# A change to a kernel

A Trainium2 kernel in raw Bass. Each change is traced through the code before it is run; then its result is given, and at the end why.

## The inputs

From the reference program:

~~~python
D_MODEL = 1024
BATCH = 1
SEQ = 1024
DEPTH = 1
D_CONV_A = D_MODEL
D_CONV_B = D_MODEL
K_SHORT = 3
K_CONF = 31
D_IN = 3 * D_CONV_A + 2 * D_CONV_B + 2 * D_MODEL
N_GROUPS = 4
EXPERTS_PER_GROUP = 8
N_EXPERTS = N_GROUPS * EXPERTS_PER_GROUP
TOP_K = 2
D_EXPERT = D_MODEL // 2
BLOCK_ROWS = 128
RMS_EPS = 1e-6
LN_EPS = 1e-5
kernel_name = "hybrid_shortconv_conformer_hmoe_block"
_drawn_inputs = setup_inputs
def setup_inputs(seed: int = 0) -> dict:
    key = jax.random.key(seed)
    ks = jax.random.split(key, 24)
    D, L = D_MODEL, DEPTH
    def nrm(k, shape, scale):
        return jax.random.normal(k, shape, jnp.float32) * scale
    return {
        "x": nrm(ks[0], (BATCH, SEQ, D), 1.0),
        "c": nrm(ks[1], (BATCH, D), 1.0),
        "w_ada": nrm(ks[2], (L, D, 6 * D), 0.5 * D ** -0.5),
        "b_ada": nrm(ks[3], (L, 6 * D), 0.02),
        "g_norm1": 1.0 + nrm(ks[4], (L, D), 0.05),
        "w_in": nrm(ks[5], (L, D, D_IN), D ** -0.5),
        "conv_a": nrm(ks[6], (L, K_SHORT, D_CONV_A), K_SHORT ** -0.5),
        "w_a_out": nrm(ks[7], (L, D_CONV_A, D), D_CONV_A ** -0.5),
        "conv_b": nrm(ks[8], (L, K_CONF, D_CONV_B), K_CONF ** -0.5),
        "b_conv_b": nrm(ks[9], (L, D_CONV_B), 0.02),
        "ln_conv_g": 1.0 + nrm(ks[10], (L, D_CONV_B), 0.05),
        "ln_conv_b": nrm(ks[11], (L, D_CONV_B), 0.02),
        "w_b_out": nrm(ks[12], (L, D_CONV_B, D), D_CONV_B ** -0.5),
        "w_o": nrm(ks[13], (L, D, D), D ** -0.5),
        "g_norm2": 1.0 + nrm(ks[14], (L, D), 0.05),
        "w_router_g": nrm(ks[15], (L, D, N_GROUPS), D ** -0.5),
        "b_router_g": nrm(ks[16], (L, N_GROUPS), 0.01),
        "w_router_e": nrm(ks[17], (L, D, N_EXPERTS), D ** -0.5),
        "b_router_e": nrm(ks[18], (L, N_EXPERTS), 0.01),
        "w_gate": nrm(ks[19], (L, N_EXPERTS, D, D_EXPERT), D ** -0.5),
        "w_up": nrm(ks[20], (L, N_EXPERTS, D, D_EXPERT), D ** -0.5),
        "w_down": nrm(ks[21], (L, N_EXPERTS, D_EXPERT, D), D_EXPERT ** -0.5),
        "g_final": 1.0 + nrm(ks[22], (D,), 0.05),
    }
def setup_inputs(seed=0):
    import zlib
    import numpy as np
    out = dict(_drawn_inputs(seed))
    spreads = {}
    factors = {'b_conv_b': 8.0,
     'ln_conv_g': 6.513,
     'ln_conv_b': 8.0,
     'g_norm2': 3.245,
     'b_router_g': 8.0,
     'b_router_e': 6.962}
    for name, (base, spread) in spreads.items():
        noise = np.random.default_rng([zlib.crc32(name.encode()), seed]).standard_normal(out[name].shape)
        drawn = base * np.exp(spread * noise) if base else spread * noise
        out[name] = __import__('jax').numpy.asarray(drawn.astype(out[name].dtype))
    for name, factor in factors.items():
        out[name] = (out[name] * factor).astype(out[name].dtype)
    return out
~~~

## The kernel

This version passes the check below. Parts that the changes do not touch are left out, as marked.

~~~python
from contextlib import ExitStack
import numpy as np
import concourse.bass as bass
from concourse import mybir
F32 = mybir.dt.float32
F32R = mybir.dt.float32r
I32 = mybir.dt.int32
ALU = mybir.AluOpType
ACT = mybir.ActivationFunctionType
AX_X = mybir.AxisListType.X
P = 128
RMS_EPS = 1e-6
LN_EPS = 1e-5
NEG = -3.0e38
KINDS = ["conf_gate", "conf_value", "short_c", "short_x", "short_b", "gate_a", "gate_b"]
W_IN_GROUP = {"short_b": 0, "short_c": 1, "short_x": 2, "conf_value": 3, "conf_gate": 4, "gate_a": 5, "gate_b": 6}
NK = len(KINDS)
W_SLOT = [0, 1, 2, 0, 1, 2, 1]
# ... lines 19 to 21 left out
PS_SLOT = [0, 1, 2, 3, 0, 1, 2]
ROW_CONV_A, ROW_BIAS_B, ROW_LN_G, ROW_LN_B, ROW_G1, ROW_SH, ROW_SC, ROW_C = 31, 34, 35, 36, 37, 38, 39, 40
N_ROWS = 41
CREDIT_SLAB = NK
CREDIT_ACT_EVAC = 4
CREDIT_DVE_EVAC = 3
# ... lines 28 to 31 left out
def slab_turn(n):
    j = n - 8 * NK
    slot = j % 3
    before = [8 * NK - 4, 8 * NK - 1, 8 * NK - 2][j] if j < 3 else n - 3
    return slot, 8 * W_PER_ROUND[slot] + j // 3, before
def encoder_block(nc, x, c, w_ada, b_ada, g_norm1, w_in, conv_a, w_a_out, conv_b, b_conv_b, ln_g, ln_b,
                  w_b_out, w_o, g_norm2, w_rg, b_rg, w_re, b_re, w_gate, w_up, w_down, g_final, out):
    S, D = x.shape
    KT = D // P
    NT = S // P
    H = S // 2
    KB, KA = conv_b.shape[0], conv_a.shape[0]
    PAD_B, PAD_A = KB // 2, KA // 2
# ... lines 45 to 47 left out
    F = w_gate.shape[2]
    FT = F // P
    PAIRS = 2 * S
    NBLK = PAIRS // P + NE
    NR = NG + NE
    assert D == S == 1024 and KT == 8 and NT == 8 and F == 512 and NBLK % 2 == 0
    with ExitStack() as ctx:
        base = (nc.sbuf_base + 63) // 64 * 64
        def at(name, offset, shape, dtype):
            return nc.alloc_sbuf_tensor_at(name, shape, dtype, offset=base + offset)
        T4 = 4 * D
        oA, oAl, oB, oBl = 0, 8 * T4, 16 * T4, 24 * T4
        oW = 32 * T4
        oS = oW + 9 * T4
        oR = oS + 4 * T4
        oM = oR + 4 * T4
        A_hi = at("A_hi", oA, [P, KT, S], F32R)
        A_lo = at("A_lo", oAl, [P, KT, S], F32R)
        B_hi = at("B_hi", oB, [P, KT, S], F32R)
        B_lo = at("B_lo", oBl, [P, KT, S], F32R)
        xn = at("xn", oB, [P, NT, D], F32)
        xnT = at("xnT", oAl, [P, KT, S], F32)
        conf = at("conf", oB, [P, KT * S], F32)
        conf_sq = at("conf_sq", oBl, [P, KT, S], F32)
        prow = at("prow", oBl, [P, D], F32)
        macc1 = at("macc1", oBl + T4, [P, 2, D], F32)
# ... lines 74 to 79 stand in the diff
        conv_acc_b = at("conv_acc_b", oBl + 4 * T4 + 32, [P, S], F32)
        gate_st = at("gate_st", oBl + 5 * T4 + 32, [P, 2, S], F32)
        w_raw = at("w_raw", oW, [P, 3, KT * P], F32)
        w_hi = at("w_hi", oW + 3 * T4, [P, 3, KT * P], F32R)
        w_lo = at("w_lo", oW + 6 * T4, [P, 3, KT * P], F32R)
        stream = at("stream", oS, [P, 4, D], F32)
        rows = at("rows", oR, [P, 4, D], F32)
# ... lines 87 to 95 left out
        s1 = at("s1", oM, [P, S], F32)
        s2 = small("s2", [P, S])
        ident = small("ident", [P, P])
        ones = small("ones", [P, P])
        mean_w = small("mean_w", [P, P])
        cols = small("cols", [P, KT, N_ROWS])
# ... lines 102 to 110 left out
        h2 = at("h2", oW + T4, [P, 2, D], F32)
        w_r = at("w_r", oW + 3 * T4, [P, KT, NR], F32)
        b_r = at("b_r", oW + 3 * T4 + 2048, [P, NR], F32)
        logits = at("logits", oW + 3 * T4 + 4096, [P, NT, NR], F32)
        tri = at("tri", oW + 3 * T4 + 8192, [P, P], F32)
        onesr = ones
        ro = [oW + 3 * T4 + 8192 + 512]
# ... lines 118 to 181 left out
        ps = ctx.enter_context(nc.psum_tensor("ps", [P, 4, S], F32))
# ... lines 183 to 189 left out
        def sem(name):
            return ctx.enter_context(nc.semaphore(name))
# ... lines 192 to 194 left out
        st_free = [sem(f"stream_free{i}") for i in range(4)]
        wr_full = [sem(f"w_raw_full{i}") for i in range(3)]
        w_hi_done, w_lo_done, pe_slab = sem("w_hi_done"), sem("w_lo_done"), sem("pe_slab")
        act_evac, dve_evac = sem("act_evac"), sem("dve_evac")
# ... lines 199 to 201 left out
        s_ssq, s_rstd, s_xn, s_xT, s_xTev = sem("ssq"), sem("rstd_x"), sem("xn_ready"), sem("xT_ps"), sem("xnT_ready")
        s_macc, s_modc, s_h, s_hhi, s_hlo = sem("macc1_ready"), sem("modc_ps"), sem("h_f32"), sem("h_hi"), sem("h_lo")
        sp_a, sp_g = sem("short_spilled"), [sem("gate_a_spilled"), sem("gate_b_spilled")]
        s_ahi, s_alo = sem("short_hi"), sem("short_lo")
        s_conf, s_mean, s_cent, s_sq, s_var = sem("conf_ready"), sem("mean_ps"), sem("centred"), sem("squared"), sem("var_ps")
        s_ln, s_lsig, s_sw, s_bhi, s_blo = sem("ln_t"), sem("ln_sig"), sem("swish"), sem("conf_hi"), sem("conf_lo")
# ... lines 208 to 225 left out
        ht_ps, ht_hi, ht_lo = sem("hT_ps"), sem("hT_hi_done"), sem("hT_lo_done")
        y_ev, y_st, h2_free, p_step, p_copy, moe_done = sem("y_evac"), sem("y_stored"), sem("h2_free"), sem("pool_step"), sem("pool_copy"), sem("moe_done")
        f_ssq, f_out, f_st = sem("f_ssq"), sem("f_out"), [sem(f"f_stored{i}") for i in range(4)]
        a_free, g_free, y_free = sem("short_free"), [sem("gate_a_free"), sem("gate_b_free")], sem("y_free")
        dve_held = sem("dve_held")
        x_full = [sem(f"x_full{i}") for i in range(NT)]
        s_a1, s_hp = sem("modulation_columns"), sem("h_f32_odd")
# ... lines 233 to 240 stand in the diff
        M_GA = M_A + KT
        M_GB = M_GA + KT
        M_G2 = M_GB + 2 * KT
        M_WO = M_G2 + 1
        M_XR = M_WO + KT
        def tile(m):
            return stream[:, m % 4, :]
        def load_tile(sp, m, src):
            if m >= 4:
                sp.wait_ge(st_free[m % 4], m // 4)
            sp.dma_start(tile(m), src).then_inc(st_full[m % 4], 16)
        def wait_tile(eng, m):
            eng.wait_ge(st_full[m % 4], 16 * (m // 4 + 1))
        def slab_in(kind, ch):
            col = W_IN_GROUP[kind] * D
            return w_in[:, bass.ds(ch * P + col, P)].rearrange("(k p) n -> p k n", p=P)
        def slab_out(n):
            j = n - NK * KT
# ... lines 259 to 262 left out
        def _(sp):
            def held(s, value):
                sp.wait_ge(s, value)
                sp.sem_inc(sp_step, 1)
            for src, r, n in ((conv_b, 0, KB), (conv_a, ROW_CONV_A, KA), (b_conv_b, ROW_BIAS_B, 1), (ln_g, ROW_LN_G, 1),
                              (ln_b, ROW_LN_B, 1), (g_norm1, ROW_G1, 1), (b_ada[0:2], ROW_SH, 2), (c, ROW_C, 1)):
                sp.dma_start(prow[r:r + n, :], src).then_inc(s_par, 16)
# ... lines 270 to 276 left out
            with sp.Fori(0, KT) as ch:
                for kind in range(NK):
                    s = W_SLOT[kind]
                    held(w_lo_done, ch * NK + (kind - W_BACK[kind] + 1 + CREDIT_SLAB))
                    sp.dma_start(raw3[:, s], slab_in(KINDS[kind], ch)).then_inc(wr_full[s], 16)
                    if kind in (0, 2, 4, 5):
                        q = (0, 2, 4, 5).index(kind)
                        held(st_free[q], ch + M_ADA2 // 4)
                        sp.dma_start(stream[:, q, :], w_ada[bass.ds(ch * P, P), (2 + q) * D:(3 + q) * D]).then_inc(st_full[q], 16)
            def load_slab(n):
                slot, _, before = slab_turn(n)
                sp.wait_ge(w_lo_done, before + 1 + CREDIT_SLAB)
                sp.dma_start(raw3[:, slot], slab_out(n)).then_inc(wr_full[slot], 16)
            n0 = NK * KT
# ... lines 291 to 309 left out
            for i in range(NT):
                load_tile(sp, M_XR + i, x[i * P:(i + 1) * P, :])
                if i == 0:
                    sp.wait_ge(pe_slab, n0 + 2 * KT + CREDIT_SLAB)
# ... lines 314 to 317 left out
            def load_gu(q, e):
                for part, w in ((0, w_gate), (1, w_up)):
                    dst = e_raw[:, q, part * D:(part + 1) * D].rearrange("p (k n) -> p k n", k=2)
                    src = w[bass.ds(e, 1), 2 * q * P:2 * (q + 1) * P, :].rearrange("a (p k) n -> p (a k) n", p=P)
                    sp.dma_start(dst, src).then_inc(e_full[q], 16)
            def load_down(q, e):
                src = w_down[bass.ds(e, 1), 2 * q * P:2 * (q + 1) * P, :].rearrange("a (k p) n -> p (a k) n", p=P)
                sp.dma_start(e_raw[:, 4 + q, :].rearrange("p (k n) -> p k n", k=2), src).then_inc(e_full[4 + q], 16)
# ... lines 326 to 338 left out
            with sp.Fori(0, NBLK) as b:
                with sp.If(b + 1 < n_blk):
# ... lines 341 to 345 left out
                    with sp.If(n_blk < b + 3):
                        for q in range(4):
                            sp.wait_ge(gu_lo, b * 4 + (4 + q + 1))
                            sp.sem_inc(e_full[q], 32)
                    e_down = expert_of(b + 1)
                    for q in range(2):
                        held(d_lo, b * 2 + (q + 1))
# ... lines 353 to 364 left out
        def _(pool):
            g = nc.gpsimd
            steps = [0]
            def step(ins):
                steps[0] += 1
                ins.then_inc(s_fill, 1)
                pool.wait_ge(s_fill, steps[0])
            def held(s, value):
                pool.wait_ge(s, value)
                pool.sem_inc(p_step, 1)
            g.memset(ones[:], 1.0)
            g.memset(mean_w[:], 1.0 / D)
            step(g.memset(ident[:], 0.0))
            step(g.affine_select(out=ident[:], in_=ident[:], compare_op=ALU.not_equal, fill=1.0, base=0,
                                 pattern=[[-1, P]], channel_multiplier=1))
            g.memset(rows[:], 0.0).then_inc(s_const, 1)
            pool.wait_ge(s_const, 1)
            pool.wait_ge(s_a1, 1)
            for k in range(1, KT, 2):
                if k >= 3:
# ... lines 385 to 391 stand in the diff
                    held(act_evac, ch * 4 + (3 + q + CREDIT_ACT_EVAC))
                    pool.dma_start(d_g[q][bass.ds(ch * P, P), :], gate_st[:, q, :]).then_inc(sp_g[q], 16)
# ... lines 394 to 399 stand in the diff
                pool.wait_ge(sp_ma, 16 * (j + 1))
                pool.sem_inc(st_free[(M_GA + j) % 4], 1)
            pool.wait_ge(pe_slab, NK * KT + 2 * KT + CREDIT_SLAB)
            pool.wait_ge(w_lo_done, NK * KT + 2 * KT + CREDIT_SLAB)
            step(g.affine_select(out=tri[:], in_=ones[:], compare_op=ALU.is_gt, fill=0.0, base=0,
                                 pattern=[[1, P]], channel_multiplier=-1))
# ... lines 406 to 414 left out
            pool.sem_inc(s_const, 1)
            for i in range(NT):
# ... lines 417 to 421 left out
                pool.sem_inc(st_free[(M_XR + i) % 4], 1)
                pool.wait_ge(sp_h2, 16 * (i + 1))
                pool.sem_inc(h2_free, 1)
# ... lines 425 to 427 left out
            def gather(slot, blk, n_copied):
                g.tensor_copy(g_idx[:, slot:slot + 1], idx_all[:, bass.ds(blk, 1)]).then_inc(p_copy, 1)
                held(p_copy, n_copied)
                g.indirect_dma_start(xg[:, slot, :], None, d_h2, bass.IndirectOffsetOnAxis(ap=g_idx[:, slot:slot + 1], axis=0),
                                     bounds_check=S - 1, oob_is_err=False).then_inc(xg_full[slot], 16)
            def scatter(rows_ap, idx_ap):
                g.indirect_dma_start(d_x1, bass.IndirectOffsetOnAxis(ap=idx_ap, axis=0), rows_ap, None,
                                     bounds_check=S - 1, oob_is_err=False, compute_op=ALU.add).then_inc(y_st, 16)
# ... lines 436 to 446 left out
            with pool.Fori(0, NBLK // 2 - 1) as pair:
                for s in range(2):
                    b = pair * 2 + (2 + s)
                    with pool.If(b < n_blk):
                        held(t_done, b + 1)
                        gather(s, b + 2, b * 2 + 2)
                        g.tensor_copy(s_idx[:, 1 - s:2 - s], idx_all[:, bass.ds(b - 1, 1)]).then_inc(p_copy, 1)
                        held(p_copy, b * 2 + 3)
                        pool.wait_ge(y_st, b * 16 - 16)
                        pool.sem_inc(y_free, 1)
                        held(y_ev, b + CREDIT_Y)
                        scatter(y_sb[:, 1 - s, :], s_idx[:, 1 - s:2 - s])
            g.tensor_copy(s_last[:], idx_all[:, bass.ds(n_blk - 1, 1)]).then_inc(p_copy, 1)
            held(p_copy, n_blk * 2 + 2)
            n_before = pool.value_load(tab[0:1, NBLK + 1:NBLK + 2], min_val=PAIRS // P - 1, max_val=NBLK - 2)
            pool.wait_ge(y_st, n_before * 16)
            held(y_ev, n_blk + CREDIT_Y)
            scatter(y_last[:], s_last[:])
            pool.wait_ge(y_st, n_blk * 16)
            pool.sem_inc(moe_done, 1)
        @block.scalar
        def _(act):
# ... lines 469 to 473 left out
            a.activation(sig_c[:], cols[:, :, ROW_C], ACT.Sigmoid).then_inc(s_sigc, 1)
            for i in range(NT):
# ... lines 476 to 479 left out
                a.activation(xn[:, i, :], xn[:, i, :], ACT.Copy, scale=rstd[:, i:i + 1]).then_inc(s_xn, 1)
            act.sem_inc(act_evac, CREDIT_ACT_EVAC)
            for q in range(2):
                act.sem_inc(g_free[q], CREDIT_FREE)
            def split(n, slot, full, before):
                act.wait_ge(wr_full[slot], full)
                act.wait_ge(pe_slab, before)
                a.copy(w_hi[:, slot, :], w_raw[:, slot, :]).then_inc(w_hi_done, 1)
            act.wait_ge(s_cols, 2)
            for kind in range(2):
                split(kind, W_SLOT[kind], 16, CREDIT_SLAB)
# ... lines 491 to 497 stand in the diff
                    n_done = ch * NK + (kind + 1 + CREDIT_SLAB)
                    if name == "conf_gate":
                        act.wait_ge(dve_evac, ch * 3 + (1 - 3 + CREDIT_DVE_EVAC))
                        act.wait_ge(pe_slab, n_done)
                        a.activation(sig_v[:], src, ACT.Sigmoid).then_inc(act_evac, 1)
                    if name == "short_c":
# ... lines 504 to 509 stand in the diff
                        act.wait_ge(pe_slab, n_done)
                        a.activation(gate_st[:, q, :], src, ACT.Sigmoid).then_inc(act_evac, 1)
                    k2, over = (kind + 2) % NK, (kind + 2) // NK
# ... lines 513 to 536 stand in the diff
                    for spilled in (sp_a, sp_g[0], sp_g[1]):
                        act.wait_ge(spilled, 16 * KT)
# ... lines 539 to 550 stand in the diff
                split2(n0 + KT + j + 2)
                if j == 1:
                    for q, slot in ((GT1, 2), (SH2, 3)):
                        act.wait_ge(s_bc, q + 1)
                        a.copy(rows[:, q, :], ps[:, slot, :]).then_inc(s_bcev, 1)
                if j == 3:
                    act.wait_ge(s_bc, 4)
                    a.copy(rows[:, GT2, :], ps[:, 3, :]).then_inc(s_bcev, 1)
            for k in range(KT):
                wait_tile(act, M_WO + k)
                act.wait_ge(pe_slab, n0 + 2 * KT + CREDIT_SLAB)
                a.copy(B_hi[:, k, :], tile(M_WO + k)).then_inc(s_ohi, 1)
            def h2_copy(i):
# ... lines 564 to 566 left out
                a.copy(s2[:], ps[:, 2, :]).then_inc(s_h2Tc, 1)
# ... lines 568 to 578 left out
            a.activation(act_warm[:], ident[:, 0:1], ACT.Sigmoid).then_inc(s_warm, 1)
            def gu_split(q, full, before):
                act.wait_ge(e_full[q], full)
                if before is not None:
                    act.wait_ge(gu_used, before)
                a.copy(e_hi[:, q, :], e_raw[:, q, :]).then_inc(gu_hi, 1)
            def d_split(q, full, before):
                act.wait_ge(e_full[4 + q], full)
                if before is not None:
                    act.wait_ge(d_used, before)
                a.copy(e_hi[:, 4 + q, :], e_raw[:, 4 + q, :]).then_inc(d_hi, 1)
            def x_hi(slot, value):
                act.wait_ge(t_done, value)
                a.copy(xT_hi[:, slot, :], ps[:, 2, :]).then_inc(xThi, 1)
            def h_hi(value):
                act.wait_ge(ht_ps, value)
                a.copy(hT_hi[:].rearrange("p f n -> p (f n)"), ps[:, 3, 0:F]).then_inc(ht_hi, 1)
            def gate(par, value, before):
# ... lines 597 to 599 left out
                a.activation(sg[:], ps[:, par, 0:F], ACT.Sigmoid).then_inc(sgd, 1)
# ... lines 601 to 631 left out
        def _(dve):
            v = nc.vector
            steps = [0]
            def step(ins):
                steps[0] += 1
                ins.then_inc(dv, 1)
                dve.wait_ge(dv, steps[0])
            def held(s, value):
                dve.wait_ge(s, value)
                dve.sem_inc(dve_held, 1)
            dve.wait_ge(s_parT, 1)
            v.tensor_copy(cols[:], ps[:, 2, 0:KT * N_ROWS]).then_inc(s_cols, 1)
# ... lines 644 to 646 left out
            dve.sem_inc(dve_evac, CREDIT_DVE_EVAC)
            dve.sem_inc(w_lo_done, CREDIT_SLAB)
            dve.sem_inc(a_free, CREDIT_FREE)
            dve.sem_inc(s_cols, 1)
            def split(slot, n_hi):
                dve.wait_ge(w_hi_done, n_hi)
                v.tensor_tensor(w_lo[:, slot, :], w_raw[:, slot, :], w_hi[:, slot, :].bitcast(F32), ALU.subtract).then_inc(w_lo_done, 1)
            def rms(stage, i):
                n = stage * NT + i + 1
                m, r, t = msq[:, i:i + 1], rstd[:, i:i + 1], newt[:, i:i + 1]
                v.tensor_scalar(m, ss[:, i:i + 1], 1.0 / D, RMS_EPS, ALU.mult, ALU.add).then_inc(s_msq, 1)
# ... lines 658 to 663 left out
            def xT_evac(i):
                dve.wait_ge(s_xT, i + 1)
                v.tensor_copy(xnT[:, :, i * P:(i + 1) * P], ps[:, i % 2, :].rearrange("p (k n) -> p k n", k=KT)).then_inc(s_xTev, 1)
            for i in range(NT):
# ... lines 668 to 671 left out
                for q in range(2):
                    m = M_ADA1 + 2 * i + q
                    wait_tile(dve, m)
                    if i == 0:
                        ins = v.tensor_scalar(macc1[:, q, :], tile(m), cols[:, i, ROW_C:ROW_C + 1], None, ALU.mult)
                    else:
                        ins = v.scalar_tensor_tensor(macc1[:, q, :], tile(m), cols[:, i, ROW_C:ROW_C + 1], macc1[:, q, :],
                                                     ALU.mult, ALU.add)
                    step(ins)
                    dve.sem_inc(st_free[m % 4], 1)
            dve.sem_inc(s_macc, 1)
            xT_evac(NT - 1)
            for kind in range(2):
                split(W_SLOT[kind], kind + 1)
            dve.wait_ge(s_modc, 1)
            step(v.tensor_tensor(modc[:], ps[:, 3, 0:2 * KT].rearrange("p (q k) -> p q k", q=2),
                                 cols[:, :, ROW_SH:ROW_SC + 1].rearrange("p k q -> p q k"), ALU.add))
            step(v.scalar_tensor_tensor(a1[:], modc[:, 1, :], 1.0, cols[:, :, ROW_G1], ALU.add, ALU.mult))
            dve.sem_inc(s_a1, 1)
# ... lines 691 to 695 left out
            def h_even(k):
                if k >= 2:
                    dve.wait_ge(s_hlo, k - 1)
                v.tensor_scalar(hsc[:, 0, :], xnT[:, k, :], a1[:, k:k + 1], modc[:, 0, k:k + 1], ALU.mult, ALU.add).then_inc(s_h, 1)
            h_even(0)
            for k in range(KT):
                if k % 2 == 0:
                    dve.wait_ge(s_h, k // 2 + 1)
                else:
                    dve.wait_ge(s_hp, k // 2 + 1)
                dve.wait_ge(s_hhi, k + 1)
                v.tensor_tensor(A_lo[:, k, :], hsc[:, k % 2, :], A_hi[:, k, :].bitcast(F32), ALU.subtract).then_inc(s_hlo, 1)
                if k % 2 == 0 and k + 2 < KT:
# ... lines 709 to 716 stand in the diff
                    ins.then_inc(dvl, 1)
                    dve.wait_ge(dvl, ch * N_STEPS + count[0])
                for kind in range(NK):
                    name = KINDS[kind]
                    src = ps[:, PS_SLOT[kind], :]
                    n_done = ch * NK + (kind + 1 + CREDIT_SLAB)
                    if kind == 0:
                        lstep(v.tensor_copy(colc[:], cols[:, bass.ds(ch, 1), :].rearrange("p a n -> p (a n)")))
                    if name == "conf_value":
                        dve.wait_ge(act_evac, ch * 4 + (1 + CREDIT_ACT_EVAC))
                        dve.wait_ge(pe_slab, n_done)
                        v.tensor_tensor(glu[:, PAD_B:PAD_B + S], src, sig_v[:], ALU.mult).then_inc(dve_evac, 1)
                        dve.wait_ge(dve_evac, ch * 3 + (1 + CREDIT_DVE_EVAC))
                    if name == "short_x":
                        dve.wait_ge(act_evac, ch * 4 + (2 + CREDIT_ACT_EVAC))
                        dve.wait_ge(pe_slab, n_done)
                        v.tensor_tensor(cx[:, PAD_A:PAD_A + S], src, c_sb[:], ALU.mult).then_inc(dve_evac, 1)
                        dve.wait_ge(dve_evac, ch * 3 + (2 + CREDIT_DVE_EVAC))
                        dve.wait_ge(a_free, ch + CREDIT_FREE)
                        for t in range(KA):
                            w = colc[:, ROW_CONV_A + t:ROW_CONV_A + t + 1]
                            if t == 0:
                                lstep(v.tensor_scalar(conv_acc_a[:], cx[:, t:t + S], w, None, ALU.mult))
                            else:
                                lstep(v.scalar_tensor_tensor(conv_acc_a[:], cx[:, t:t + S], w, conv_acc_a[:], ALU.mult, ALU.add))
                    if name == "short_b":
# ... lines 743 to 772 stand in the diff
            def ln_t(k):
# ... lines 774 to 789 stand in the diff
                v.tensor_tensor(tile(M_GA + j), ps[:, j % 2, :], tile(M_GA + j), ALU.mult).then_inc(s_ma, 1)
                split2(n0 + j + 2)
                if j == 1:
                    dve.wait_ge(s_mean, 1)
# ... lines 794 to 800 stand in the diff
                    dve.wait_ge(s_lnv, 1)
# ... lines 802 to 813 stand in the diff
                wait_tile(dve, mg)
                step(v.tensor_tensor(s1[:], ps[:, j % 2, :], tile(mg), ALU.mult))
                dve.sem_inc(ev2, 1)
                dve.sem_inc(st_free[mg % 4], 1)
                wait_tile(dve, mm)
                if j >= 1:
                    dve.wait_ge(s_mlo, j)
                else:
                    dve.wait_ge(s_blo, KT)
                v.tensor_tensor(s2[:], s1[:], tile(mm), ALU.add).then_inc(s_m, 1)
                dve.wait_ge(s_m, j + 1)
                dve.sem_inc(st_free[mm % 4], 1)
                dve.wait_ge(s_mhi, j + 1)
                v.tensor_tensor(A_lo[:, j, :], s2[:], A_hi[:, j, :].bitcast(F32), ALU.subtract).then_inc(s_mlo, 1)
                split2(n0 + KT + j + 2)
                if j == 3:
                    dve.wait_ge(s_bc, A2 + 1)
                    step(v.tensor_copy(rows[:, A2, :], ps[:, 2, :]))
                    dve.sem_inc(s_bcdv, 1)
            wait_tile(dve, M_G2)
            step(v.scalar_tensor_tensor(rows[:, A2, :], rows[:, A2, :], 1.0, tile(M_G2), ALU.add, ALU.mult))
            dve.sem_inc(st_free[M_G2 % 4], 1)
            for k in range(KT):
                dve.wait_ge(s_ohi, k + 1)
                v.tensor_tensor(B_lo[:, k, :], tile(M_WO + k), B_hi[:, k, :].bitcast(F32), ALU.subtract).then_inc(s_olo, 1)
                dve.wait_ge(s_olo, k + 1)
                dve.sem_inc(st_free[(M_WO + k) % 4], 1)
            dve.wait_ge(s_bcev, 3)
            def logits_evac(i):
                dve.wait_ge(s_lg, i + 1)
                dve.wait_ge(s_wr_in, 64)
                v.tensor_tensor(logits[:, i, :], ps[:, 3, 0:NR], b_r[:], ALU.add).then_inc(s_lgev, 1)
            for i in range(NT):
                xt = tile(M_XR + i)
                dve.wait_ge(pe_o, i + 1)
                step(v.tensor_tensor(s1[:], ps[:, i % 2, :], rows[:, GT1, :], ALU.mult))
                dve.sem_inc(ev2, 1)
                wait_tile(dve, M_XR + i)
                v.tensor_tensor(xt, s1[:], xt, ALU.add).then_inc(s_x1, 1)
# ... lines 853 to 861 left out
                v.tensor_tensor(hh, hh, rows[:, SH2, :], ALU.add).then_inc(s_h2, 1)
# ... lines 863 to 880 left out
            dve.sem_inc(s_e, 1)
# ... lines 882 to 954 left out
            def x_lo(slot, value):
                dve.wait_ge(xThi, value)
                v.tensor_tensor(xT_lo[:, slot, :], ps[:, 2, :], xT_hi[:, slot, :].bitcast(F32), ALU.subtract).then_inc(xTlo, 1)
# ... lines 958 to 962 left out
            def h_lo(value):
                dve.wait_ge(ht_hi, value)
                v.tensor_tensor(hT_lo[:].rearrange("p f n -> p (f n)"), ps[:, 3, 0:F],
                                hT_hi[:].rearrange("p f n -> p (f n)").bitcast(F32), ALU.subtract).then_inc(ht_lo, 1)
            def y_out(dst, blk, used):
                dve.wait_ge(d_used, used)
                v.scalar_tensor_tensor(dst, ps[:, 3, :], w_all[:, bass.ds(blk, 1)], rows[:, GT2, :], ALU.mult, ALU.mult).then_inc(y_ev, 1)
# ... lines 970 to 1008 left out
        def _(pe):
            t = nc.tensor
            def three(dst, st_hi, st_lo, mv_hi, mv_lo, first, last):
                t.matmul(dst, st_hi, mv_hi, start=first, stop=False)
                t.matmul(dst, st_hi, mv_lo, start=False, stop=False)
                return t.matmul(dst, st_lo, mv_hi, start=False, stop=last)
            pe.sem_inc(pe_slab, CREDIT_SLAB)
            pe.wait_ge(s_fill, 2)
            pe.wait_ge(s_par, 16 * 8)
            for k in range(KT):
                last = t.transpose(ps[:, 2, k * N_ROWS:(k + 1) * N_ROWS], prow[0:N_ROWS, k * P:(k + 1) * P], ident[0:N_ROWS, 0:N_ROWS])
            last.then_inc(s_parT, 1)
            for i in range(NT):
                pe.wait_ge(s_xn, i + 1)
                if i >= 2:
                    pe.wait_ge(s_xTev, i - 1)
                for k in range(KT):
                    last = t.transpose(ps[:, i % 2, k * P:(k + 1) * P], xn[:, i, k * P:(k + 1) * P], ident[:])
                last.then_inc(s_xT, 1)
            pe.wait_ge(s_macc, 1)
            pe.wait_ge(s_const, 1)
            for q in range(2):
# ... lines 1031 to 1037 stand in the diff
                    for h in range(2):
# ... lines 1039 to 1074 stand in the diff
                last.then_inc(s_bc, 1)
            for j in range(KT):
                slot, _, _ = slab_turn(n0 + KT + j)
                pe.wait_ge(w_lo_done, n0 + KT + j + 1 + CREDIT_SLAB)
                if j < 2:
                    pe.wait_ge(s_ma, KT - 1 + j)
                else:
                    pe.wait_ge(ev2, j - 1)
                for k in range(KT):
                    if j == 0:
                        pe.wait_ge(s_blo, k + 1)
                    for h in range(2):
                        ch_ = slice(h * H, (h + 1) * H)
                        last = three(ps[:, j % 2, ch_], w_hi[:, slot, k * P:(k + 1) * P], w_lo[:, slot, k * P:(k + 1) * P],
                                     B_hi[:, k, ch_], B_lo[:, k, ch_], k == 0, k == KT - 1)
                last.then_inc(pe_slab, 1)
# ... lines 1091 to 1097 left out
            def h2_transpose(i):
# ... lines 1099 to 1103 left out
                for k in range(KT):
                    last = t.transpose(ps[:, 2, k * P:(k + 1) * P], h2[:, i % 2, k * P:(k + 1) * P], ident[:])
                last.then_inc(s_h2T, 1)
            def router(i):
# ... lines 1108 to 1113 left out
                for k in range(KT):
                    last = t.matmul(ps[:, 3, 0:NR], s2[:, k * P:(k + 1) * P], w_r[:, k, :], start=(k == 0), stop=(k == KT - 1))
                last.then_inc(s_lg, 1)
            pe.wait_ge(s_mlo, KT)
            for i in range(NT):
                pe.wait_ge(ev2, KT - 1 + i)
                for k in range(KT):
                    if i == 0:
                        pe.wait_ge(s_olo, k + 1)
                    for h in range(2):
                        ch_ = slice(h * H, (h + 1) * H)
                        last = three(ps[:, i % 2, ch_], A_hi[:, k, i * P:(i + 1) * P], A_lo[:, k, i * P:(i + 1) * P],
                                     B_hi[:, k, ch_], B_lo[:, k, ch_], k == 0, k == KT - 1)
                last.then_inc(pe_o, 1)
# ... lines 1128 to 1141 left out
            t.matmul(ps[0:NE, 3, H:H + 1], tri_i[0:NE, 0:NE], nb_e[:], start=True, stop=True).then_inc(s_pend, 1)
            def inverse(k):
                pe.wait_ge(s_ohr, k + 1)
                for i in range(NT):
                    last = t.matmul(ps[:, 2, 0:2 * NBLK], oh_r[:, k, i, :], inv_b[:, k, i].rearrange("p c b -> p (c b)"),
# ... lines 1147 to 1153 left out
            def rows_transpose(slot):
                for k in range(KT):
                    pair_k = xg[:, slot, k // 2 * 2 * P:(k // 2 + 1) * 2 * P].rearrange("t (p w) -> t w p", w=2)
                    cols_k = pair_k[:, k % 2, :]
                    last = t.transpose(ps[:, 2, k * P:(k + 1) * P], cols_k, ident[:])
                last.then_inc(t_done, 1)
            def hidden_transpose():
                for f in range(FT):
                    last = t.transpose(ps[:, 3, f * P:(f + 1) * P], hid[:, f * P:(f + 1) * P], ident[:])
                last.then_inc(ht_ps, 1)
            def gate_up(q, par, b):
                pe.wait_ge(gu_lo, b * 4 + (q + 1))
                for kk in range(2):
                    k = 2 * q + kk
                    for part in range(2):
                        mv = slice(part * D + kk * F, part * D + (kk + 1) * F)
                        last = three(ps[:, par, part * F:(part + 1) * F], xT_hi[:, par, k * P:(k + 1) * P], xT_lo[:, par, k * P:(k + 1) * P],
                                     e_hi[:, q, mv], e_lo[:, q, mv], k == 0, k == KT - 1)
                last.then_inc(gu_used, 1)
            def down(q, value):
                pe.wait_ge(d_lo, value)
                for kk in range(2):
                    f = 2 * q + kk
                    for h in range(2):
                        ch_ = slice(kk * D + h * H, kk * D + (h + 1) * H)
                        last = three(ps[:, 3, h * H:(h + 1) * H], hT_hi[:, f, :], hT_lo[:, f, :],
# ... lines 1180 to 1215 left out
def kernel(**inputs):
# ... lines 1217 to 1230 left out
    S, D = arrays["in_x_dram"].shape
# ... lines 1232 to 1235 left out
~~~

## The check

Each version is built for the chip and then run in the instruction-level simulator with its race detector on. The run must end, and the outputs must be finite and agree with the reference within bounds. A version can fail by a data race, a semaphore race, a deadlock, NaN or inf, wrong values, a read of memory that it has not written, or a refusal by the build. The simulator fills memory that was never written with NaN and refuses most reads of bytes that still belong to an earlier tile.

## Change 1, to the kernel above

~~~diff
--- before.py
+++ after.py
@@ -74,6 +74,9 @@
         hsc = at("hsc", oBl + 6 * T4, [P, 2, S], F32)
         junk0 = at("junk0", oBl + 5 * T4, [P, D], F32)
         sig_v = at("sig_v", oBl, [P, S], F32)
+        conf_sum = at("conf_sum", oBl, [P, S], F32)
+        ln_sig1 = at("ln_sig1", oBl + 7 * T4, [P, S], F32)
+        ln_sw0 = at("ln_sw0", oBl + 6 * T4, [P, S], F32)
         c_sb = at("c_sb", oBl + T4, [P, S], F32)
         cx = at("cx", oBl + 2 * T4, [P, S + 2 * PAD_A], F32)
         conv_acc_a = at("conv_acc_a", oBl + 3 * T4 + 32, [P, S], F32)
@@ -233,8 +236,10 @@
         sp_step = sem("sync_step")
         s_msq, s_root = sem("mean_square"), sem("root")
         s_lnv, s_lnr = sem("ln_var"), sem("ln_root")
+        s_lastk, s_csum, s_sqs = sem("last_slab_k"), sem("conf_sum"), sem("squares_summed")
         s_warm = sem("act_table")
         block = ctx.enter_context(nc.Block())
+        LN_STEPS = {4: [0, 1], 5: [2, 3, 4], 6: [5, 6, 7]}
         M_ADA1 = 0
         M_ADA2 = M_ADA1 + 2 * KT
         M_A = M_ADA2 + 4 * KT
@@ -385,7 +390,10 @@
                     pool.wait_ge(s_hlo, k - 1)
                 g.tensor_scalar(hsc[:, 1, :], xnT[:, k, :], a1[:, k:k + 1], modc[:, 0, k:k + 1], ALU.mult, ALU.add).then_inc(s_hp, 1)
             pool.wait_ge(s_cols, 2)
-            with pool.Fori(0, KT) as ch:
+            pool.wait_ge(s_xT, NT)
+            running = conf[:, (KT - 1) * S:KT * S]
+            g.memset(running, 0.0).then_inc(s_csum, 1)
+            def channel(ch):
                 held(dve_evac, ch * 3 + (3 + CREDIT_DVE_EVAC))
                 pool.dma_start(d_a[bass.ds(ch * P, P), :], conv_acc_a[:]).then_inc(sp_a, 16)
                 for q in range(2):
@@ -394,6 +402,15 @@
                 for spilled, free in ((sp_a, a_free), (sp_g[0], g_free[0]), (sp_g[1], g_free[1])):
                     pool.wait_ge(spilled, ch * 16 + 16)
                     pool.sem_inc(free, 1)
+            with pool.Fori(0, KT - 1) as ch:
+                channel(ch)
+                held(s_conf, ch + 1)
+                pool.wait_ge(s_csum, ch + 1)
+                g.tensor_tensor(running, running, conf[:, bass.ds(ch * S, S)], ALU.add).then_inc(s_csum, 1)
+            pool.wait_ge(dve_evac, (KT - 1) * 3 + 1 + CREDIT_DVE_EVAC)
+            pool.wait_ge(s_csum, KT)
+            g.tensor_copy(conf_sum[:], running).then_inc(s_csum, 1)
+            channel(KT - 1)
             for j in range(KT):
                 pool.wait_ge(s_ma, j + 1)
                 pool.dma_start(d_ma[j * P:(j + 1) * P, :], tile(M_GA + j)).then_inc(sp_ma, 16)
@@ -491,7 +508,7 @@
             act.wait_ge(s_a1, 1)
             for k in range(KT):
                 a.activation(A_hi[:, k, :], xnT[:, k, :], ACT.Identity, scale=a1[:, k:k + 1], bias=modc[:, 0, k:k + 1]).then_inc(s_hhi, 1)
-            with act.Fori(0, KT) as ch:
+            def channel(ch, last):
                 for kind in range(NK):
                     name = KINDS[kind]
                     src = ps[:, PS_SLOT[kind], :]
@@ -504,6 +521,14 @@
                         act.wait_ge(dve_evac, ch * 3 + (2 - 3 + CREDIT_DVE_EVAC))
                         act.wait_ge(pe_slab, n_done)
                         a.copy(c_sb[:], src).then_inc(act_evac, 1)
+                    if last and kind == NK - 1:
+                        for k in range(KT):
+                            wait_tile(act, M_A + k)
+                            if k < KT - 1:
+                                act.wait_ge(s_lastk, k + 1)
+                            else:
+                                act.wait_ge(pe_slab, n_done)
+                            a.copy(A_hi[:, k, :], tile(M_A + k)).then_inc(s_ahi, 1)
                     if name in ("gate_a", "gate_b"):
                         q = 0 if name == "gate_a" else 1
                         act.wait_ge(g_free[q], ch + CREDIT_FREE)
@@ -513,24 +538,26 @@
                     s = W_SLOT[k2]
                     split(None, s, ch * (16 * W_PER_ROUND[s]) + 16 * (over * W_PER_ROUND[s] + W_TURN[k2] + 1),
                           ch * NK + (kind + 2 - W_BACK[k2] + 1 + CREDIT_SLAB))
+            with act.Fori(0, KT - 1) as ch:
+                channel(ch, False)
+            channel(KT - 1, True)
             n0 = NK * KT
-            for k in range(KT):
-                wait_tile(act, M_A + k)
-                act.wait_ge(pe_slab, n0 + CREDIT_SLAB)
-                a.copy(A_hi[:, k, :], tile(M_A + k)).then_inc(s_ahi, 1)
             def split2(n):
                 if n < n0 + 2 * KT:
                     slot, turn, before = slab_turn(n)
                     split(n, slot, 16 * (turn + 1), before + 1 + CREDIT_SLAB)
             def swish_in(k):
+                u = conf[:, k * S:(k + 1) * S]
+                g_col, b_col = cols[:, k, ROW_LN_G:ROW_LN_G + 1], cols[:, k, ROW_LN_B:ROW_LN_B + 1]
                 act.wait_ge(s_ln, k + 1)
-                if k >= 1:
-                    act.wait_ge(s_sw, k)
-                a.activation(s1[:], conf[:, k * S:(k + 1) * S], ACT.Sigmoid, scale=cols[:, k, ROW_LN_G:ROW_LN_G + 1],
-                             bias=cols[:, k, ROW_LN_B:ROW_LN_B + 1]).then_inc(s_lsig, 1)
+                if k >= 2:
+                    act.wait_ge(s_sw, k - 1)
+                a.activation((ln_sig1 if k % 2 else s1)[:], u, ACT.Sigmoid, scale=g_col, bias=b_col).then_inc(s_lsig, 1)
+                act.wait_ge(s_lsig, 2 * k + 1)
+                a.activation(u, u, ACT.Identity, scale=g_col, bias=b_col).then_inc(s_lsig, 1)
             def conf_hi(k):
                 act.wait_ge(s_sw, k + 1)
-                a.copy(B_hi[:, k, :], s2[:]).then_inc(s_bhi, 1)
+                a.copy(B_hi[:, k, :], (s2 if k % 2 else ln_sw0)[:]).then_inc(s_bhi, 1)
             for j in range(KT):
                 split2(n0 + j + 2)
                 if j == 1:
@@ -539,12 +566,14 @@
                     for k in range(KT):
                         act.wait_ge(s_cent, k + 1)
                         a.activation(conf_sq[:, k, :], conf[:, k * S:(k + 1) * S], ACT.Square).then_inc(s_sq, 1)
-                if j == 4:
+                if j == 3:
                     act.wait_ge(s_lnv, 1)
                     a.activation(s1[:], ps[:, 3, :], ACT.Sqrt).then_inc(s_lnr, 1)
-                for k in {4: [0, 1], 5: [2, 3], 6: [4, 5], 7: [6, 7]}.get(j, []):
+                for k in LN_STEPS.get(j, []):
                     swish_in(k)
-                    conf_hi(k)
+                    if k >= 1:
+                        conf_hi(k - 1)
+            conf_hi(KT - 1)
             for j in range(KT):
                 act.wait_ge(s_m, j + 1)
                 a.copy(A_hi[:, j, :], s2[:]).then_inc(s_mhi, 1)
@@ -709,8 +738,9 @@
                     h_even(k + 2)
             dve.wait_ge(s_rows_in, 16)
             TAPS = {1: range(0, 5), 2: range(5, 11), 3: range(11, 15), 4: range(15, 21), 5: range(21, 26), 6: range(26, KB)}
+            LAST_TAPS = {1: range(0, 5), 2: range(5, 11), 3: range(11, 15), 6: range(15, KB)}
             N_STEPS = 1 + 4 + KB - 1 + KA
-            with dve.Fori(0, KT) as ch:
+            def channel(ch, last):
                 count = [0]
                 def lstep(ins):
                     count[0] += 1
@@ -743,30 +773,38 @@
                         dve.wait_ge(pe_slab, n_done)
                         v.tensor_tensor(conv_acc_a[:], src, conv_acc_a[:], ALU.mult).then_inc(dve_evac, 1)
                     k2 = (kind + 2) % NK
-                    split(W_SLOT[k2], ch * NK + (kind + 3))
+                    if not (last and kind == NK - 1):
+                        split(W_SLOT[k2], ch * NK + (kind + 3))
                     if kind in (0, 2, 4, 6):
                         q = kind // 2
                         dve.wait_ge(st_full[q], ch * 16 + 16 * (M_ADA2 // 4 + 1))
                         lstep(v.scalar_tensor_tensor(rows[:, q, :], stream[:, q, :], colc[:, ROW_C:ROW_C + 1], rows[:, q, :],
                                                      ALU.mult, ALU.add))
                         dve.sem_inc(st_free[q], 1)
-                    for t in TAPS.get(kind, []):
+                    if last and kind == NK - 1:
+                        for k in range(KT):
+                            dve.wait_ge(s_ahi, k + 1)
+                            v.tensor_tensor(A_lo[:, k, :], tile(M_A + k), A_hi[:, k, :].bitcast(F32), ALU.subtract).then_inc(s_alo, 1)
+                            dve.wait_ge(s_alo, k + 1)
+                            dve.sem_inc(st_free[(M_A + k) % 4], 1)
+                        split(W_SLOT[k2], ch * NK + (kind + 3))
+                    for t in (LAST_TAPS if last else TAPS).get(kind, []):
                         w = colc[:, t:t + 1]
                         if t == 0:
                             lstep(v.tensor_scalar(conv_acc_b[:], glu[:, t:t + S], w, colc[:, ROW_BIAS_B:ROW_BIAS_B + 1], ALU.mult, ALU.add))
                         elif t < KB - 1:
                             lstep(v.scalar_tensor_tensor(conv_acc_b[:], glu[:, t:t + S], w, conv_acc_b[:], ALU.mult, ALU.add))
                         else:
+                            if last:
+                                dve.wait_ge(s_csum, KT + 1)
                             v.scalar_tensor_tensor(conf[:, bass.ds(ch * S, S)], glu[:, t:t + S], w, conv_acc_b[:],
                                                    ALU.mult, ALU.add).then_inc(s_conf, 1)
                             held(s_conf, ch + 1)
                 assert count[0] == N_STEPS, count
+            with dve.Fori(0, KT - 1) as ch:
+                channel(ch, False)
+            channel(KT - 1, True)
             n0 = NK * KT
-            for k in range(KT):
-                dve.wait_ge(s_ahi, k + 1)
-                v.tensor_tensor(A_lo[:, k, :], tile(M_A + k), A_hi[:, k, :].bitcast(F32), ALU.subtract).then_inc(s_alo, 1)
-                dve.wait_ge(s_alo, k + 1)
-                dve.sem_inc(st_free[(M_A + k) % 4], 1)
             def split2(n):
                 if n < n0 + 2 * KT:
                     split(slab_turn(n)[0], n + 1)
@@ -774,16 +812,23 @@
                 u = conf[:, k * S:(k + 1) * S]
                 v.tensor_tensor(u, ps[:, 3, :], u, ALU.mult).then_inc(s_ln, 1)
             def swish(k):
-                u = conf[:, k * S:(k + 1) * S]
-                dve.wait_ge(s_lsig, k + 1)
-                step(v.tensor_scalar(u, u, cols[:, k, ROW_LN_G:ROW_LN_G + 1], cols[:, k, ROW_LN_B:ROW_LN_B + 1], ALU.mult, ALU.add))
+                dve.wait_ge(s_lsig, 2 * k + 2)
+                if k >= 2:
+                    dve.wait_ge(s_blo, k - 1)
+                v.tensor_tensor((s2 if k % 2 else ln_sw0)[:], conf[:, k * S:(k + 1) * S], (ln_sig1 if k % 2 else s1)[:],
+                                ALU.mult).then_inc(s_sw, 1)
                 if k >= 1:
-                    dve.wait_ge(s_blo, k)
-                v.tensor_tensor(s2[:], u, s1[:], ALU.mult).then_inc(s_sw, 1)
-                if k + 1 < KT:
-                    ln_t(k + 1)
+                    conf_lo(k - 1)
+                if k + 2 < KT:
+                    ln_t(k + 2)
+            def conf_lo(k):
                 dve.wait_ge(s_bhi, k + 1)
-                v.tensor_tensor(B_lo[:, k, :], s2[:], B_hi[:, k, :].bitcast(F32), ALU.subtract).then_inc(s_blo, 1)
+                v.tensor_tensor(B_lo[:, k, :], (s2 if k % 2 else ln_sw0)[:], B_hi[:, k, :].bitcast(F32), ALU.subtract).then_inc(s_blo, 1)
+            def add_squares(k, other, ready, n):
+                dve.wait_ge(s_sq, ready)
+                if n:
+                    dve.wait_ge(s_sqs, n)
+                v.tensor_tensor(conf_sq[:, k, :], conf_sq[:, k, :], conf_sq[:, other, :], ALU.add).then_inc(s_sqs, 1)
             for j in range(KT):
                 dve.wait_ge(pe_slab, n0 + j + 1 + CREDIT_SLAB)
                 wait_tile(dve, M_GA + j)
@@ -794,7 +839,15 @@
                     for k in range(KT):
                         u = conf[:, k * S:(k + 1) * S]
                         v.scalar_tensor_tensor(u, ps[:, 2, :], -1.0, u, ALU.mult, ALU.add).then_inc(s_cent, 1)
-                if j == 4:
+                        if k == 3:
+                            add_squares(0, 1, 2, 0)
+                        if k == 5:
+                            add_squares(2, 3, 4, 0)
+                    add_squares(0, 2, 4, 2)
+                    add_squares(4, 5, 6, 0)
+                    add_squares(6, 7, 8, 0)
+                    add_squares(4, 6, 8, 5)
+                if j == 3:
                     dve.wait_ge(s_cent, KT)
                     dve.wait_ge(s_var, 1)
                     v.tensor_scalar(ps[:, 3, :], ps[:, 3, :], LN_EPS, None, ALU.add).then_inc(s_lnv, 1)
@@ -802,12 +855,14 @@
                     dve.wait_ge(s_lnr, 1)
                     step(v.reciprocal(s1[:], s1[:]))
                     step(v.tensor_tensor(s2[:], s1[:], s1[:], ALU.mult))
-                    step(v.tensor_tensor(s2[:], s2[:], ps[:, 3, :], ALU.mult))
-                    step(v.tensor_scalar(s2[:], s2[:], -0.5, 1.5, ALU.mult, ALU.add))
-                    step(v.tensor_tensor(ps[:, 3, :], s1[:], s2[:], ALU.mult))
+                    step(v.scalar_tensor_tensor(s2[:], s2[:], -0.5, ps[:, 3, :], ALU.mult, ALU.mult))
+                    step(v.scalar_tensor_tensor(ps[:, 3, :], s2[:], 1.5, s1[:], ALU.add, ALU.mult))
                     ln_t(0)
-                for k in {4: [0, 1], 5: [2, 3], 6: [4, 5], 7: [6, 7]}.get(j, []):
+                    ln_t(1)
+                for k in LN_STEPS.get(j, []):
                     swish(k)
+                if j == 6:
+                    conf_lo(KT - 1)
             for j in range(KT):
                 mg, mm = M_GB + 2 * j, M_GB + 2 * j + 1
                 dve.wait_ge(pe_slab, n0 + KT + j + 1 + CREDIT_SLAB)
@@ -1031,7 +1086,7 @@
                 for k in range(KT):
                     last = t.matmul(ps[:, 3, q * KT + k:q * KT + k + 1], macc1[:, q, k * P:(k + 1) * P], ones[:, 0:1], start=True, stop=True)
             last.then_inc(s_modc, 1)
-            def slab_product(slot, dst, k_ready=None):
+            def slab_product(slot, dst, k_ready=None, k_done=None, between=None):
                 for k in range(KT):
                     if k_ready is not None:
                         pe.wait_ge(k_ready, k + 1)
@@ -1039,36 +1094,51 @@
                         cols_h = slice(h * H, (h + 1) * H)
                         last = three(dst[:, cols_h], w_hi[:, slot, k * P:(k + 1) * P], w_lo[:, slot, k * P:(k + 1) * P],
                                      A_hi[:, k, cols_h], A_lo[:, k, cols_h], k == 0, k == KT - 1)
+                    if k_done is not None and k < KT - 1:
+                        last.then_inc(k_done, 1)
+                    if between is not None and between[0] == k:
+                        between[1]()
                 return last
             PS_FREE = {
                 0: (dve_evac, 3, CREDIT_DVE_EVAC + 0), 1: (act_evac, 4, CREDIT_ACT_EVAC - 1), 2: (act_evac, 4, CREDIT_ACT_EVAC + 0),
                 3: (dve_evac, 3, CREDIT_DVE_EVAC - 1), 4: (act_evac, 4, CREDIT_ACT_EVAC + 1), 5: (dve_evac, 3, CREDIT_DVE_EVAC + 1),
                 6: (act_evac, 4, CREDIT_ACT_EVAC + 2)}
-            with pe.Fori(0, KT) as ch:
+            def channel(ch, last):
                 for kind in range(NK):
                     s, per, off = PS_FREE[kind]
                     pe.wait_ge(s, ch * per + off)
                     pe.wait_ge(w_lo_done, ch * NK + (kind + 1 + CREDIT_SLAB))
-                    slab_product(W_SLOT[kind], ps[:, PS_SLOT[kind], :], s_hlo if kind == 0 else None).then_inc(pe_slab, 1)
+                    slab_product(W_SLOT[kind], ps[:, PS_SLOT[kind], :], s_hlo if kind == 0 else None,
+                                 s_lastk if last and kind == NK - 1 else None).then_inc(pe_slab, 1)
+            with pe.Fori(0, KT - 1) as ch:
+                channel(ch, False)
+            channel(KT - 1, True)
             n0 = NK * KT
-            def statistic(dst, src, ready, done):
-                for k in range(KT):
-                    pe.wait_ge(ready, k + 1)
+            def statistic(dst, parts, done):
+                for n, part in enumerate(parts):
                     for h in range(2):
-                        last = t.matmul(dst[:, h * H:(h + 1) * H], mean_w[:], src(k, h), start=(k == 0), stop=(k == KT - 1))
+                        last = t.matmul(dst[:, h * H:(h + 1) * H], mean_w[:], part[:, h * H:(h + 1) * H],
+                                        start=(n == 0), stop=(n == len(parts) - 1))
                 last.then_inc(done, 1)
-            pe.wait_ge(act_evac, CREDIT_ACT_EVAC + 4 * KT)
+            def mean():
+                pe.wait_ge(act_evac, CREDIT_ACT_EVAC + 4 * KT)
+                pe.wait_ge(s_csum, KT + 1)
+                pe.wait_ge(s_conf, KT)
+                statistic(ps[:, 2, :], [conf_sum[:], conf[:, (KT - 1) * S:KT * S]], s_mean)
+            def variance():
+                pe.wait_ge(s_sqs, 6)
+                statistic(ps[:, 3, :], [conf_sq[:, 0, :], conf_sq[:, 4, :]], s_var)
             pe.wait_ge(dve_evac, CREDIT_DVE_EVAC + 3 * KT)
             for j in range(KT):
                 slot, _, _ = slab_turn(n0 + j)
                 pe.wait_ge(w_lo_done, n0 + j + 1 + CREDIT_SLAB)
+                if j == 1:
+                    pe.wait_ge(act_evac, CREDIT_ACT_EVAC + 4 * KT - 1)
                 if j >= 2:
                     pe.wait_ge(s_ma, j - 1)
-                slab_product(slot, ps[:, j % 2, :], s_alo if j == 0 else None).then_inc(pe_slab, 1)
+                slab_product(slot, ps[:, j % 2, :], s_alo if j == 0 else None, None, (5, variance) if j == 3 else None).then_inc(pe_slab, 1)
                 if j == 1:
-                    statistic(ps[:, 2, :], lambda k, h: conf[:, k * S + h * H:k * S + (h + 1) * H], s_conf, s_mean)
-                if j == 4:
-                    statistic(ps[:, 3, :], lambda k, h: conf_sq[:, k, h * H:(h + 1) * H], s_sq, s_var)
+                    mean()
             def rows_sum(q, slot):
                 for h in range(2):
                     last = t.matmul(ps[:, slot, h * H:(h + 1) * H], ones[:], rows[:, q, h * H:(h + 1) * H], start=True, stop=True)
~~~

### Trace

1. Hunks in order.
 - New aliases: conf_sum at oBl, ln_sw0 at oBl+6·T4, ln_sig1 at oBl+7·T4.
 - New semaphores s_lastk, s_csum, s_sqs; table LN_STEPS.
 - Pool: memset of conf chunk 7, running sum, channel 7 peeled, copy to conf_sum.
 - Scalar: channel 7 peeled, A_hi loads moved into its kind 6; swish split into sigmoid plus affine with alternating buffers; Sqrt moved to j=3.
 - Vector: A_lo moved into kind 6, LAST_TAPS, squares summed, shorter Newton step, swish pipelined.
 - Tensor: s_lastk per k, mean from two parts after j=1, variance from two parts inside j=3, act_evac wait split.

2. The running sum. `running` is bytes oB+7·T4, which xn[:,7] also holds. The last reader of xn is the transpose, and `pool.wait_ge(s_xT, NT)` waits for all eight. s_csum becomes 1 at the memset. The add for ch=0 waits for 1 and makes 2, ch=3 makes 5, ch=6 makes 8. `wait_ge(s_csum, KT)` is 8, and the copy makes 9. Each add first has `held(s_conf, ch + 1)`. The adds are ordinary fp32 SBUF work with each core on its own partitions.

3. Can Vector overwrite chunk 7 before the copy reads it? Its last tap waits for `s_csum, KT + 1`, which is 9. Can conf_sum overwrite a live sig_v? Pool waits for dve_evac of 7·3+1 plus credit, the conf_value product of channel 7 and the last reader of sig_v. `mean` waits for s_csum 9 and s_conf 8, and covers chunks 0 to 6 plus 7 exactly once. conf_sq[:,0] reuses conf_sum's bytes only after s_cent, which follows s_mean.

4. A_hi overwritten during the last slab. PE increments s_lastk after both halves of k, for k=0..6, and slab completion stands for k=7. Matmuls complete in program order, as the Trainium skill's TensorE page has it, so s_lastk ≥ k+1 means A_hi[k] and A_lo[k] were read. Scalar then writes A_hi[k], and Vector writes A_lo[k] after s_ahi. Kind 6 is the last reader of the old data.

5. Does moving this block make a cycle? M_A = 16+32 = 48, so tiles 0..3 need slots 0..3 freed by the channel-7 w_ada work. Slot 3 is freed by `dve.sem_inc(st_free[q], 1)` in kind 6, printed before the new A_lo block. Tile 4 needs A_lo[0], which needs A_hi[0], which needs tile 0. Tile data comes from the short spill; Pool issues it once dve_evac reaches 24 plus credit, before it waits for the gates, and conf_sum asks only for earlier events. Vector reaches short_b without waiting on the postponed taps.

6. Slab loading around the move. The lo part of slab 56 is made at kind 5; that of 57 is now after A_lo. Its hi part on Scalar comes after A_hi as well. Loads of 56, 57 and 58 need w_lo counts 53, 56 and 55 plus credit, all reached by kind 4. SP's lines 291 to 309 are left out, so whether SP asks for a gate spill or slab 60 ahead of the M_A tiles cannot be seen.

7. PSUM reuse. j=0 writes slot 0, last read by short_b; the dve_evac wait of 24 covers it. j=1 writes slot 1, last read by gate_a, the 31st act_evac, which `4 * KT - 1` covers. Slot 2 held gate_b, and `mean` waits for 32. Variance uses slot 3, whose last evacuation was short_x. The interrupted j=3 accumulation is in slot 1, in other banks, so its written-bits survive.

8. Squares. Vector issues (0,1), (2,3), (0,2), (4,5), (6,7), (4,6): six increments. (0,2) waits for s_sqs 2, (4,6) for s_sqs 5 and s_sq 8. Parts 0 and 4 then hold all eight squares, and PE waits for 6. Is PE stuck waiting at j=3? Vector does this in its j=1, which needs pe_slab for j=1 only, and Scalar's squares need only s_cent, already issued ahead of each add. The lo of slab n0+3 is also made before the statistics, so PE can get there.

9. Newton step. s2 = s1², then (s2·−0.5)·v, then (s2+1.5)·s1: the same formula. Each scalar_tensor_tensor has one PSUM input. `step` waits between them. Scalar's Sqrt at j=3 waits for s_lnv, after variance is complete.

10. Swish buffers. For k=0, s_lsig gets 1 at the sigmoid and 2 at the affine; swish(0) waits for 2. For k=4, Scalar waits for s_sw 3, so swish(2) has read s1; Vector waits for s_blo 3, so conf_lo(2) has finished with ln_sw0. For k=7, s_lsig must be 16 and s_blo 6. The affine writes u only after `s_lsig, 2 * k + 1`, when the sigmoid has read it. ln_sw0 and ln_sig1 lie on squares 6 and 7, read last before s_sqs 6, which precedes s_var, for which Vector waited.

11. B_lo over those aliases. conf_lo(6) writes oBl+6·T4, the same bytes it reads as ln_sw0: an aligned elementwise overwrite, after s_bhi 7. conf_lo(7) writes the ln_sig1 bytes; `s_bhi, 8` follows s_sw 8, so swish(7) has read them. B_hi[k] covers conf chunk k only after s_sw k+1. The second loop overwrites s2 only after s_blo 8.

12. Could conf_lo(7) at Vector j=6 hang? It needs conf_hi(7), which follows Scalar's j=7 `split2(n0+9)`. That asks for pe_slab through j=6, already met, and slab n0+9 in memory. Its load needs the lo of n0+6, made at Vector j=4. It would hang only if SP put that load behind a tile that needs Vector j=7; that order too is in the omitted lines. Slots freed through M_GA+6 let loads run to M_GA+10, so there is slack.

13. PE's second phase waits for s_blo 8 by its last k, so rstd in slot 3 is finished with before any later row sum there. Reassociated sums change only fp32 rounding.

14. No printed line gives a race or a wrong value. The riskiest access is the early A_hi overwrite, closed by the s_lastk wait; the remaining risk is a deadlock through SP's unseen order. The forecast is a pass.

Verdict before the run: it passes the check (chance of passing: 81 in 100).

### Result

The version passed the check. It also gave the right result on a Trainium2 chip.

## Why change 1 passed

A near version deadlocked:

~~~text
DeadlockException: Deadlock detected!
simulate(): machine quiescent with 42 timeline(s) still parked — deadlock:
  core 0 I-1273: parked on SemWait { wait: SyncWait { sync_type: semaphore, id: 109, ant_name: Some("stream_full3"), wait_mode: sem_ge_imm, wait_value: Some(208), wait_reg: None }, receive_overhead_ns: 4 }
  core 0 I-2259: parked on SemWait { wait: SyncWait { sync_type: semaphore, id: 117, ant_name: Some("w_hi_done"), wait_mode: sem_ge_imm, wait_value: Some(58), wait_reg: None }, receive_overhead_ns: 7 }
[cut]
~~~

From that version to this one:

~~~diff
--- before.py
+++ after.py
@@ -774,5 +774,6 @@
                         v.tensor_tensor(conv_acc_a[:], src, conv_acc_a[:], ALU.mult).then_inc(dve_evac, 1)
                     k2 = (kind + 2) % NK
-                    split(W_SLOT[k2], ch * NK + (kind + 3))
+                    if not (last and kind == NK - 1):
+                        split(W_SLOT[k2], ch * NK + (kind + 3))
                     if kind in (0, 2, 4, 6):
                         q = kind // 2
@@ -787,4 +788,5 @@
                             dve.wait_ge(s_alo, k + 1)
                             dve.sem_inc(st_free[(M_A + k) % 4], 1)
+                        split(W_SLOT[k2], ch * NK + (kind + 3))
                     for t in (LAST_TAPS if last else TAPS).get(kind, []):
                         w = colc[:, t:t + 1]
~~~

The easiest place to break was Vector's order at channel 7, kind 6. Scalar there copies all eight tiles into `A_hi` before its own `split`, so `w_hi_done` 58 (slab 57) follows `wait_tile(act, M_A + k)` for every k.

With M_A = 48, tile 51 lies in slot 3: `st_full[3]` must reach 16·13 = 208. SP loads it only at `st_free[3]` ≥ 12. Vector supplies 4 increments from the first w_ada pass and 8 from the channels, the last by `dve.sem_inc(st_free[q], 1)` in this same kind 6.

The near version ran `split(W_SLOT[k2], ch * NK + (kind + 3))` before that increment, waiting for 49 + 6 + 3 = 58. The message shows both ends: I-1273 parked on `stream_full3` 208, likely Scalar, and I-2259 on `w_hi_done` 58, likely Vector. Vector needed Scalar's later copy, Scalar needed the tile, and SP needed Vector's later increment.

`if not (last and kind == NK - 1):` skips the early split, and the moved one runs after the slot is freed and the `A_lo` loop done. The `A_lo` loop also frees slots 0 to 3 for tiles 52 to 55. The deciding rule comes from the code's in-order waits; the message confirms the cycle.

The trace in hindsight. The forecast was right. Steps 5 and 6 decided it: slot 3 is freed before the `A_lo` block, and the lo of slab 57 is made after it, as its hi on Scalar follows `A_hi`. They did not join these into the cycle that the moved split avoids. Step 9 is false: "Each scalar_tensor_tensor has one PSUM input". The first has one, `ps[:, 3, :]`; the second reads `s2` and `s1`, both SBUF, so none, and only writes PSUM. Step 8 is false where it says "Scalar's squares need only s_cent": ahead of them Scalar also has `act.wait_ge(spilled, 16 * KT)` for all three spills. Those spills wait only for events of the channels, so no hang follows. Steps 6 and 12 left SP's order open in omitted lines; the completed run settles that it causes no hang in this version.

To carry over. When work that waits on loaded tiles is moved ahead of a split on one engine, check that the consumer engine frees the tiles' slots before it waits for that split's result.
